# A change to a kernel

A Trainium2 kernel in Tile for eight cores. Each change is traced through the code before it is run; then its result is given, and at the end why.

## The inputs

From the reference program:

~~~python
D_MODEL = 1024
BATCH = 1
SEQ = 256
DEPTH = 2
HEAD_DIM = 64
ROPE_THETA = 10000.0
Q_BLOCK = 128
NORM_EPS = 1e-6
NEG_INF = -1e30
NSA_HEADS = 8
NSA_GROUPS = 2
NSA_HPG = NSA_HEADS // NSA_GROUPS
CMP_LEN = 32
CMP_STRIDE = 16
CMP_HIDDEN = 256
SEL_LEN = 64
SEL_TOPN = 16
WINDOW = 512
FORCE_SCORE = 1e4
RET_HEADS = 4
RET_QK_DIM = 64
RET_V_DIM = 128
RET_CHUNK = 128
FOX_HEADS = 8
D_FF = 2816
N_EXPERTS = 8
TOP_K = 2
D_FF_EXPERT = 3584
N_DENSE = (DEPTH + 1) // 2
N_MOE = DEPTH // 2
NSA_Q = NSA_HEADS * HEAD_DIM
NSA_KV = NSA_GROUPS * HEAD_DIM
RET_QK = RET_HEADS * RET_QK_DIM
RET_V = RET_HEADS * RET_V_DIM
FOX_W = FOX_HEADS * HEAD_DIM
IN_SPLITS = (NSA_Q, NSA_KV, NSA_KV, NSA_KV, NSA_KV, NSA_KV, NSA_KV, 3 * NSA_HEADS,
             RET_QK, RET_QK, RET_V, RET_V,
             FOX_W, FOX_W, FOX_W, FOX_HEADS,
             3 * D_MODEL)
D_IN = sum(IN_SPLITS)
kernel_name = 'hybrid_nsa_retention_fox_moe_block'
_drawn_inputs = setup_float32
def setup_float32(seed: int = 0) -> dict:
    key = jax.random.key(0)
    keys = iter(jax.random.split(key, 32))
    def nrm(shape, scale):
        return jax.random.normal(next(keys), shape, jnp.float32) * scale
    D = D_MODEL
    L_dh = CMP_LEN * HEAD_DIM
    return {
        'x': nrm((BATCH, SEQ, D), 1.0),
        'c': nrm((BATCH, D), 1.0),
        'ada_w': nrm((DEPTH, D, 6 * D), 0.5 * D ** -0.5),
        'ada_b': nrm((DEPTH, 6 * D), 0.02),
        'norm_mix': 1.0 + nrm((DEPTH, D), 0.02),
        'norm_ffn': 1.0 + nrm((DEPTH, D), 0.02),
        'w_in': nrm((DEPTH, D, D_IN), D ** -0.5),
        'cmp_k_pe': nrm((DEPTH, CMP_LEN, HEAD_DIM), 0.1),
        'cmp_k_w1': nrm((DEPTH, L_dh, CMP_HIDDEN), L_dh ** -0.5),
        'cmp_k_w2': nrm((DEPTH, CMP_HIDDEN, HEAD_DIM), CMP_HIDDEN ** -0.5),
        'cmp_v_pe': nrm((DEPTH, CMP_LEN, HEAD_DIM), 0.1),
        'cmp_v_w1': nrm((DEPTH, L_dh, CMP_HIDDEN), L_dh ** -0.5),
        'cmp_v_w2': nrm((DEPTH, CMP_HIDDEN, HEAD_DIM), CMP_HIDDEN ** -0.5),
        'fox_f_bias': 3.0 + nrm((DEPTH, FOX_HEADS), 0.5),
        'w_read_nsa': nrm((DEPTH, NSA_Q, D), NSA_Q ** -0.5),
        'w_read_ret': nrm((DEPTH, RET_V, D), RET_V ** -0.5),
        'w_read_fox': nrm((DEPTH, FOX_W, D), FOX_W ** -0.5),
        'w_out': nrm((DEPTH, D, D), D ** -0.5),
        'ffn_w1': nrm((N_DENSE, D, D_FF), D ** -0.5),
        'ffn_w3': nrm((N_DENSE, D, D_FF), D ** -0.5),
        'ffn_w2': nrm((N_DENSE, D_FF, D), D_FF ** -0.5),
        'router_w': nrm((N_MOE, D, N_EXPERTS), D ** -0.5),
        'moe_w1': nrm((N_MOE, N_EXPERTS, D, D_FF_EXPERT), D ** -0.5),
        'moe_w3': nrm((N_MOE, N_EXPERTS, D, D_FF_EXPERT), D ** -0.5),
        'moe_w2': nrm((N_MOE, N_EXPERTS, D_FF_EXPERT, D), D_FF_EXPERT ** -0.5),
        'final_norm': 1.0 + nrm((D,), 0.02),
    }
def setup_float32(seed=0):
    import zlib
    import numpy as np
    out = dict(_drawn_inputs(seed))
    spreads = {}
    factors = {'norm_mix': 4.91,
     'norm_ffn': 3.58,
     'cmp_k_pe': 8.0,
     'cmp_k_w2': 2.843,
     'cmp_v_pe': 6.912,
     'final_norm': 2.804}
    for name, (base, spread) in spreads.items():
        noise = np.random.default_rng([zlib.crc32(name.encode()), seed]).standard_normal(out[name].shape)
        drawn = base * np.exp(spread * noise) if base else spread * noise
        out[name] = __import__('jax').numpy.asarray(drawn.astype(out[name].dtype))
    for name, factor in factors.items():
        out[name] = (out[name] * factor).astype(out[name].dtype)
    return out
def setup_inputs():
    return {k: jnp.asarray(v).astype(jnp.bfloat16) for k, v in setup_float32(0).items()}
~~~

## The kernel

This version passes the check below. Parts that the changes do not touch are left out, as marked.

~~~python
import math
import numpy as np
import ml_dtypes
import concourse.bass as bass
from concourse import mybir
BF = mybir.dt.bfloat16
F32 = mybir.dt.float32
H = mybir.dt.float16
U16 = mybir.dt.uint16
ALU = mybir.AluOpType
ACTF = mybir.ActivationFunctionType
AX = mybir.AxisListType
AXES = ("core_a", "core_b", "hbm")
GROUPS = [list(range(8))]
EPS = 1e-6
NEG = -1e30
TMW = 352
CAP = 96
NX = 2
NCH = 14
PW = 262
def input_shard_spec():
# ... lines 23 to 44 left out
def _tables():
# ... lines 46 to 66 left out
    ang = np.arange(256, dtype=np.float64)[None, :] * np.tile(inv, 4)[:, None]
# ... lines 68 to 86 left out
def kernel(tc, ins, outs):
    nc = tc.nc
    pe, dve, act, pool, sp = nc.tensor, nc.vector, nc.scalar, nc.gpsimd, nc.sync
    T = {k: nc.inline_tensor(v, name="tab_" + k) for k, v in _tables().items()}
    pid = nc.partition_id()
    SYNC = mybir.DependencyInfo(mybir.DependencyClass.Sync, mybir.DependencyReason.DATA)
    ORDERED = {pe.engine, dve.engine, act.engine}
    with (
        tc.sbuf_pool(name="cst", bufs=1) as cp,
        tc.sbuf_pool(name="acts", bufs=1) as ap,
        tc.sbuf_pool(name="tmp", bufs=1) as tp,
        tc.sbuf_pool(name="arena", bufs=1) as rp,
        tc.psum_pool(name="ps", bufs=8) as pp,
    ):
        _cnt = [0]
        _chain = []
        pace = [2400]
        def load(out, in_, k=None):
# ... lines 105 to 113 left out
            for a in range(k1):
                y = slice(a * sh[1] // k1, (a + 1) * sh[1] // k1)
                for b in range(k2):
                    o_, i_ = out, in_
                    if k2 > 1:
                        z = slice(b * sh[2] // k2, (b + 1) * sh[2] // k2)
                        o_, i_ = out[:, y, z], in_[:, y, z]
                    elif k1 > 1:
# ... lines 122 to 125 left out
                    for j, tj in reversed(_chain):
                        if acc >= pace[0]:
                            tc.add_manual_dep(i.ins, j.ins.name, SYNC, reason="pace")
# ... lines 129 to 131 left out
        CB = 12288
        OFF = {"ada": 0, "f13": CB, "f2": 23552}
# ... lines 134 to 138 left out
        RING = (o_ + 31) // 32 * 32
        assert RING >= 5 * CB
        def wt(nm, shape, l):
            return rp.tile(shape, BF, name=f"{nm}_{l}", offset=OFF[nm])
        def PS(dt=F32):
            _cnt[0] += 1
            w = 512 if dt == F32 else 1024
            return pp.tile([128, w], dt, name=f"ps{_cnt[0]}", tag="ps")
        def mm(out, lhsT, rhs, start, stop):
            return pe.matmul(out, lhsT=lhsT, rhs=rhs, start=start, stop=stop)
        def warm(n, after=None):
            p = PS()
            for _ in range(n):
                if after is None:
                    mm(p[:, 0:256], identb, identb_t[:, 2:4, :], True, True)
                else:
                    mm(p[:, 0:256], identb, after, True, True)
        def tt_(name="t"):
            return tp.tile([128, 257], F32, name=name, tag="t", bufs=4)
        def rab(name="rab"):
            return tp.tile([128, 256], F32, name=name, tag="rab", bufs=4)
        rows = cp.tile([32, 128], BF, name="rows")
        rowp = cp.tile([64, 128], BF, name="rowp")
        ada = [None, None]
        def load_ada(l):
            w = wt("ada", [128, 8, 768], l)
            for h in range(2):
                load(
                    w[:, :, h * 384 : (h + 1) * 384],
                    ins["ada_w"][l, :, h * 384 : (h + 1) * 384].rearrange("(k p) f -> p k f", p=128),
                    None if l else 1,
                )
            ada[l] = w
        load_ada(0)
        act.dma_start(out=rows[0:8, :], in_=ins["c"][0, :].rearrange("(k p) -> k p", p=128))
        identb_t = cp.tile([128, 4, 128], BF, name="cbt")
# ... lines 175 to 180 left out
        xs = cp.tile([128, 2, 128], BF, name="xs")
        act.dma_start(out=xs[:], in_=ins["x"][0].rearrange("(j p) d -> p j d", p=128))
        colsb = cp.tile([128, 64], BF, name="colsb")
        nhalf = cp.tile([128, 2], F32, name="nhalf")
        pool.memset(nhalf[:], -0.5)
        tanh0 = cp.tile([128, 2], F32, name="tanh0")
        act.activation(tanh0[:], nhalf[:], ACTF.Tanh)
        identf = cp.tile([128, 128], F32, name="identf")
        identh_t = cp.tile([128, 128], H, name="identh")
        identh = identh_t[:]
        Rmf = cp.tile([128, 128], F32, name="Rmf")
        cs = cp.tile([128, 4, 256], F32, name="cs")
        U = cp.tile([128, 256], H, name="U")
        iota1 = cp.tile([128, 256], H, name="iota1")
        cmt = cp.tile([128, 2, 16], F32, name="cm")
        dec = cp.tile([128, 256], F32, name="dec")
        fb = cp.tile([128, 2], BF, name="fb")
        rw = cp.tile([128, 8], BF, name="rw")
        def load_tables():
            load(cs[:, 0:2], T["cs"][:, :, :])
            pool.tensor_copy(cs[0:64, 2:4], cs[0:64, 0:2])
            pool.memset(cs[64:128, 2], 1.0)
            pool.memset(cs[64:128, 3], 0.0)
            load(Rmf[:], T["Rm"][:, :])
        def load_tables2():
            load(cmt[:], T["cm"][:, :, :])
            load(identh_t[:], T["ch"][:, :])
            load(U[:], T["U"][:, :])
            for l in range(2):
                for q, nm in enumerate(("cmp_k_pe", "cmp_v_pe")):
                    b = l * 32 + q * 16
                    load(rowp[b : b + 16, :], ins[nm][l].rearrange("(j h) d -> j (h d)", h=2))
            load(fb[:], ins["fox_f_bias"][:, :].rearrange("l o -> o l").to_broadcast([128, 2]))
            load(dec[:], T["dec"][bass.ds(pid * 128, 128), :])
        zero = cp.tile([1, 128], BF, name="zero")
        pool.memset(zero[:], 0.0)
        rt = PS(BF)
        pe.transpose(rt[:, 0:25], rows[0:25, :], identb[0:25, 0:25])
        cols = cp.tile([128, 25], F32, name="cols")
# ... lines 220 to 223 left out
        xT = ap.tile([128, 256], F32, name="xT", tag="xT", bufs=2)
        dve.tensor_copy(xT[:], xp[:, 0:256])
        th = tp.tile([128, 8], F32, name="thc")
        act.activation(th[:], cols[:, 0:8], ACTF.Tanh, scale=0.5)
        sc2 = tp.tile([128, 8], F32, name="sc2")
        dve.scalar_tensor_tensor(sc2[:], in0=th[:], scalar=1.0, in1=cols[:, 0:8], op0=ALU.add, op1=ALU.mult)
        scb = cp.tile([128, 8], H, name="scb")
        dve.tensor_scalar(scb[:], in0=sc2[:], scalar1=0.5, scalar2=None, op0=ALU.mult)
        _ag = [0]
        def allgather(mine, w, pool_=None, tag=None, bufs=1):
            _ag[0] += 1
            ev = (pool_ or ap).tile([128, 8, w], H, name=f"ev{_ag[0]}", tag=tag or f"ev{_ag[0]}", bufs=bufs)
            with tc.collective(replica_groups=GROUPS, shared_outs=[ev[:]], sems=1) as cc:
                (recv,) = cc.sems
                inc = cc.remote_dma_broadcast_einops(
                    ev[:].bitcast(U16), mine.bitcast(U16), remote_sem=recv, repeat="R p f -> S p R f"
                )
                cc.wait_inc(recv, inc, acquire=[ev[:]])
            return ev
        mods, shs = [None, None], [None, None]
        def mod_mm(l, mine):
            w = ada[l]
            p = PS()
            for j in range(6):
                for k in range(8):
                    mm(p[:, j : j + 1], w[:, k, j * 128 : (j + 1) * 128], scb[:, k : k + 1], k == 0, k == 7)
            dve.tensor_tensor(mine.bitcast(F32), in0=p[:, 0:6], in1=cols[:, 8 + 6 * l : 14 + 6 * l], op=ALU.add)
        def mod_fin(l, ev):
            g = cp.tile([128, 48], F32, name="modg")
            dve.tensor_copy(g[:].rearrange("p (r c) -> p r c", c=6), ev.bitcast(F32))
            m = cp.tile([128, 8], F32, name=f"mod{l}")
            dve.tensor_copy(m[:, 0:6], g[:].rearrange("p (j s) -> p j s", s=8)[:, :, bass.ds(pid, 1)].rearrange("p j o -> p (j o)"))
# ... lines 256 to 259 left out
            sh = cp.tile([128, 2, 8], H, name=f"sh{l}")
            dve.tensor_copy(sh[:, 0, :], g[:, 0:8])
            dve.tensor_tensor(sh[:, 1, :], in0=g[:, 0:8], in1=sh[:, 0, :], op=ALU.subtract)
            sh2 = cp.tile([128, 8], F32, name=f"shf{l}")
            dve.tensor_copy(sh2[:], g[:, 24:32])
            mods[l], shs[l] = m, (sh, sh2)
        modp = cp.tile([128, 12], H, name="modp")
        mod_mm(0, modp[:])
        mod_fin(0, allgather(modp[:], 12, cp)[:])
        last = [None]
        def send_x(x, gsc, sh, low=False, route=False):
            w = PW + 48 if route else PW + 258 if low else PW
            pay = ap.tile([128, w], H, name=f"pay{_ag[0]}", tag="pay")
            sq = tp.tile([128, 256], BF, name="sq")
            act.activation(sq[:], x[:], ACTF.Square, scale=1.0 / 32)
            dve.tensor_scalar(pay[:, 0:256], in0=x[:], scalar1=gsc, scalar2=None, op0=ALU.mult)
            if route:
                yl = tp.tile([128, 258], H, name="yl")
                dve.scalar_tensor_tensor(yl[:, 0:256], in0=x[:], scalar=gsc, in1=pay[:, 0:256], op0=ALU.mult, op1=ALU.subtract)
            elif low:
                dve.scalar_tensor_tensor(pay[:, PW : PW + 256], in0=x[:], scalar=gsc, in1=pay[:, 0:256], op0=ALU.mult, op1=ALU.subtract)
            if sh is not None:
                pool.tensor_copy(pay[:, 256:257], sh)
                if route:
                    pool.tensor_tensor(yl[:, 256:257], in0=sh, in1=pay[:, 256:257], op=ALU.subtract)
                elif low:
                    pool.tensor_tensor(pay[:, PW + 256 : PW + 257], in0=sh, in1=pay[:, 256:257], op=ALU.subtract)
                    pool.memset(pay[:, PW + 257 : PW + 258], 0.0)
            else:
                pool.memset(pay[:, 256:257], 0.0)
            pool.memset(pay[:, 257:258], 0.0)
            p = PS()
            for j in range(2):
                mm(p[:, j : j + 1], sq[:, j * 128 : (j + 1) * 128], onesb[:, 0:1], True, True)
            dve.tensor_scalar(pay[:, 258:262].bitcast(F32), in0=p[:, 0:2], scalar1=EPS / 8, scalar2=None, op0=ALU.add)
            if route:
                p = PS()
                for j in range(3):
                    for q, y in enumerate((pay, yl)):
                        c = slice(j * 128, (j + 1) * 128)
                        mm(p[:, j * 8 : j * 8 + 8], y[:, c] if j < 2 else y[:, 256:257].to_broadcast([128, 128]), rw[:], q == 0, q == 1)
                act.copy(pay[:, PW : PW + 48].bitcast(F32), p[:, 0:24])
            last[0] = pay
            return allgather(pay[:], w, tag="evx" if low and not route else "evo")
        def get_rstd(ev):
            ss = tp.tile([128, 2], F32, name="ss")
            dve.tensor_reduce(
                ss[:], in_=ev[:, :, 258:262].bitcast(F32).rearrange("p r j -> p j r"), axis=AX.X, op=ALU.add
            )
            r = tp.tile([128, 2], F32, name="rstd", bufs=2)
            pool.tensor_tensor(r[:], in0=ss[:], in1=nhalf[:], op=ALU.pow)
            return r
        def rstd_row(r):
            p = PS()
            for j in range(2):
                mm(p[:, j * 128 : (j + 1) * 128], r[:, j : j + 1].to_broadcast([128, 128]), identf[:], True, True)
            rx = tp.tile([128, 257], F32, name="rx")
            pool.memset(rx[:, 256:257], 1.0)
            act.copy(rx[:, 0:256], p[:, 0:256])
            return rx
        W = {}
        def load_in(l):
# ... lines 322 to 324 left out
            def new(nm, n):
                W[nm] = wt(nm, [128, 8, n], l)
                return W[nm]
            def ld(w, c, s, n):
                load(w[:, :, c : c + n], src[l, :, s].rearrange("(k p) f -> p k f", p=128))
# ... lines 330 to 338 left out
            w = new("TM", TMW)
            ld(w, 320, slice(1280, 1304), 24)
            ld(w, 344, slice(4376, 4384), 8)
            ld(w, 0, bass.ds(896 + g64, 64), 64)
            ld(w, 64, bass.ds(1152 + g64, 64), 64)
# ... lines 344 to 382 left out
        def mixing(l, ev, x, m):
            w = dict(W)
            sh = shs[l][0]
            TM = w["TM"]
            def wcol(nm, c=0):
                return lambda k: w[nm][:, k, c : c + 128]
            def proj(lhs, low=False, lo=0):
                p = PS()
                for k in range(8):
                    mm(p[lo:128, 0:257], lhs(k), ev[:, k, 0:257], k == 0, k == 7 and not low)
                if low:
                    for k in range(8):
                        mm(p[lo:128, 0:257], lhs(k), ev[:, k, PW : PW + 257], False, k == 7)
                return p
            def evac(p, rx, lo=0):
                t = tt_()
                dve.tensor_tensor(t[lo:128], in0=p[lo:128, 0:257], in1=rx[lo:128], op=ALU.mult)
                return t
            half = bass.ds((pid % 2) * 128, 128)
            def tmbias():
                bp = PS()
                for k in range(8):
                    mm(bp[:, 0:TMW], sh[:, 0, k : k + 1].to_broadcast([128, 128]), TM[:, k, :], k == 0, False)
                    mm(bp[:, 320:TMW], sh[:, 1, k : k + 1].to_broadcast([128, 128]), TM[:, k, 320:TMW], False, k == 7)
                b = tp.tile([128, TMW], F32, name="btm")
                act.copy(b[:], bp[:, 0:TMW])
                return b
            r = get_rstd(ev)
            vt = ap.tile([128, 2, 320], H, name=f"vt{l}", tag="vt")
            zg = tp.tile([128, 2, 32], F32, name="zg")
            def tmproj(j):
                p = PS()
                for k in range(8):
                    mm(p[:, 0:TMW], ev[:, k, j * 128 : (j + 1) * 128], TM[:, k, :], k == 0, False)
                    mm(p[:, 320:TMW], ev[:, k, PW + j * 128 : PW + (j + 1) * 128], TM[:, k, 320:TMW], False, k == 7)
                return p
            def zgate(j, p):
                dve.scalar_tensor_tensor(
                    zg[:, j, :], in0=p[:, 320:352], scalar=r[:, j : j + 1], in1=bias_tm[:, 320:352], op0=ALU.mult, op1=ALU.add
                )
            def vtok(j, p):
                dve.scalar_tensor_tensor(
                    vt[:, j, :], in0=p[:, 0:320], scalar=r[:, j : j + 1], in1=bias_tm[:, 0:320], op0=ALU.mult, op1=ALU.add
                )
            def rot(t, z):
                p = PS()
                mm(p[z, 0:257], Rmf[z, z], t[z, :], True, True)
                return p
            def rope_a(t, c, z):
                a = rab("ra")
                act.activation(a[z], t[z, 0:256], ACTF.Identity, bias=t[z, 256:257])
                pool.tensor_tensor(a[z], in0=a[z], in1=cs[z, c, :], op=ALU.mult)
                return a
            def rope_s(p, z):
                rbs = tp.tile([128, 1], F32, name="rbs", bufs=2)
                act.copy(rbs[z], p[z, 256:257])
                return rbs
            def rope_b(p, rbs, c, z):
                b = rab("rb")
                dve.scalar_tensor_tensor(b[z], in0=p[z, 0:256], scalar=rbs[z], in1=cs[z, c + 1, :], op0=ALU.add, op1=ALU.mult)
                return b
            def rope_o(a, b, nm, eng, z):
                o = tp.tile([128, 256], F32, name="q" + nm)
                eng.tensor_tensor(o[z], in0=a[z], in1=b[z], op=ALU.add)
                return o
            al, hi_ = slice(0, 128), slice(64, 128)
            def split(dst, src, n):
                dve.tensor_copy(dst[:, :, 0:n], src)
                dve.tensor_tensor(dst[:, :, n : 2 * n], in0=src, in1=dst[:, :, 0:n], op=ALU.subtract)
            def pairs(src, h0, nm, eng):
                x2 = tp.tile([128, 2, 256], H, name="x2" + nm)
                z = slice(h0, h0 + 64)
                o0, o1 = slice(0, 64), slice(64, 128)
                own, oth = (o0, o1) if h0 == 0 else (o1, o0)
                so, st_ = (0, 1) if h0 == 0 else (1, 0)
# ... lines 458 to 462 left out
                else:
                    eng.tensor_tensor(x2[oth, 1, 1:256], in0=src[z, 1:256], in1=x2[own, 0, 0:255], op=ALU.subtract)
                    first = tp.tile([128, 1], H, name="first")
# ... lines 466 to 468 left out
            def hid_bias():
                p = PS()
                for q in range(2):
                    o_ = l * 32 + q * 16
                    for j in range(16):
                        mm(p[q * 64 : q * 64 + 64, 0:1], w["kv1"][:, q, j, :], colsb[:, o_ + j : o_ + j + 1], j == 0, j == 15)
                b = tp.tile([128, 1], F32, name="hbias")
                act.copy(b[:], p[:, 0:1])
                return b
            def hid_mm(h, x2, q):
                for j in range(16):
                    mm(h[q * 64 : q * 64 + 64, 0:30], w["kv1"][:, q, j, :], x2[:, :, 2 * j : 2 * j + 225 : 16], j == 0, j == 15)
            def hid_a(h, hb_):
                lo = tp.tile([128, 15], F32, name="cl")
                act.copy(lo[:], h[:, 15:30])
                hv = tp.tile([128, 15], F32, name="ch")
                dve.scalar_tensor_tensor(hv[:], in0=h[:, 0:15], scalar=hb_[:], in1=lo[:], op0=ALU.add, op1=ALU.add)
                t = tp.tile([128, 15], F32, name="ct")
                act.activation(t[:], hv[:], ACTF.Tanh, scale=0.5)
                return hv, t
            def hid_b(hv, t):
                u = tp.tile([128, 15], F32, name="cu")
                dve.scalar_tensor_tensor(u[:], in0=t[:], scalar=1.0, in1=hv[:], op0=ALU.add, op1=ALU.mult)
                s = tp.tile([128, 30], H, name="cs")
                dve.tensor_scalar(s[:, 0:15], in0=u[:], scalar1=0.5, scalar2=None, op0=ALU.mult)
                dve.scalar_tensor_tensor(s[:, 15:30], in0=u[:], scalar=0.5, in1=s[:, 0:15], op0=ALU.mult, op1=ALU.subtract)
                return allgather(s[:], 30, tp, "evc")
            def scores(q, k, fox=False):
                S = PS()
                mm(S[:, 0:128], q[:, 0:128], k[:, 0:128], True, False)
                mm(S[:, 128:384], q[:, 128:256], k[:, 0:256], False, False)
                if fox:
                    for h in range(2):
                        mm(S[:, 0:128], lneg[:, h, 0:1].to_broadcast([128, 128]), U[:, 0:128], False, False)
                        mm(S[:, 128:384], lneg[:, h, 0:1].to_broadcast([128, 128]), U[:, 0:256], False, False)
                        mm(S[:, 256:384], lneg[:, h, 1:2].to_broadcast([128, 128]), U[:, 0:128], False, False)
                mm(S[:, 0:128], identb, cmask, False, False)
                mm(S[:, 256:384], identb, cmask, False, True)
                return S
            def smax(S):
                mx = tp.tile([128, 2], F32, name="mx", bufs=2)
                dve.reduce_max(mx[:, 0:1], in_=S[:, 0:128], axis=AX.X)
                dve.reduce_max(mx[:, 1:2], in_=S[:, 128:384], axis=AX.X)
                nm = tp.tile([128, 2], F32, name="nm", bufs=2)
                dve.tensor_scalar(nm[:], in0=mx[:], scalar1=-0.125, scalar2=None, op0=ALU.mult)
                return nm
            def sexp(S, nm):
                P = tp.tile([128, 384], H, name="P", bufs=3)
                sm = tp.tile([128, 2], F32, name="sm", bufs=3)
                act.activation(P[:, 0:128], S[:, 0:128], ACTF.Exp, bias=nm[:, 0:1], scale=0.125, accum_out=sm[:, 0:1])
                act.activation(P[:, 128:384], S[:, 128:384], ACTF.Exp, bias=nm[:, 1:2], scale=0.125, accum_out=sm[:, 1:2])
                return P, sm
            def diag(sm, g, eng=dve):
                rc = tp.tile([128, 2], F32, name="rc", bufs=2)
                dve.reciprocal(rc[:], sm[:])
                if g is not None:
                    rg_ = tp.tile([128, 2], F32, name="rgt", bufs=2)
                    eng.tensor_tensor(rg_[:], in0=rc[:], in1=gate[:, :, g], op=ALU.mult)
                    rc = rg_
                D = tp.tile([128, 2, 128], H, name="D", bufs=2)
                for j in range(2):
                    eng.tensor_scalar(D[:, j, :], in0=identh, scalar1=rc[:, j : j + 1], scalar2=None, op0=ALU.mult)
                return D
            def ptrans(P, D):
                PT = PS()
                mm(PT[:, 0:128], P[:, 0:128], D[:, 0, :], True, True)
                mm(PT[:, 128:256], P[:, 128:256], D[:, 1, :], True, True)
                mm(PT[:, 256:384], P[:, 256:384], D[:, 1, :], True, True)
                return PT
            def ptcopy(PT):
                pt = tp.tile([128, 384], H, name="pt", bufs=2)
                act.copy(pt[:], PT[:, 0:384])
                return pt
            def values(pt, v, O, first, last):
                mm(O[:, 0:256], v[:, 0, :], pt[:, 0:256], first, False)
                mm(O[:, 128:256], v[:, 1, :], pt[:, 256:384], False, last)
# ... lines 545 to 565 left out
            bk = pairs(kv, 0, "k", dve)
            bv = pairs(kv, 64, "v", pool)
            sA = rope_s(rA, al)
            zgate(0, pT0)
# ... lines 570 to 592 left out
            fz = tp.tile([128, 2], F32, name="fz")
# ... lines 594 to 596 left out
            fabs = tp.tile([128, 2], F32, name="fabs")
            dve.scalar_tensor_tensor(fabs[:], in0=fz[:], scalar=-1.0, in1=fz[:], op0=ALU.mult, op1=ALU.max)
            gz = tp.tile([128, 2, 3], F32, name="gz")
# ... lines 600 to 602 left out
            gth = tp.tile([128, 2, 3], F32, name="gth")
            fe = tp.tile([128, 2], F32, name="fe")
            act.activation(fe[:], fabs[:], ACTF.Exp, scale=-1.0)
            act.activation(gth[:], gz[:], ACTF.Tanh, scale=0.5)
            fl = tp.tile([128, 2], F32, name="fl")
            act.activation(fl[:], fe[:], ACTF.Ln, bias=1.0)
            fmin = tp.tile([128, 2], F32, name="fmin")
            dve.tensor_scalar(fmin[:], in0=fz[:], scalar1=0.0, scalar2=None, op0=ALU.min)
# ... lines 611 to 616 left out
            aE = tp.tile([128, 128], F32, name="aE")
# ... lines 618 to 620 left out
            fd = tp.tile([128, 2], F32, name="fd")
            dve.tensor_tensor(fd[:], in0=fl[:], in1=fmin[:], op=ALU.subtract)
            ln8 = tp.tile([128, 2], F32, name="ln8")
            dve.tensor_scalar(ln8[:], in0=fd[:], scalar1=8.0, scalar2=None, op0=ALU.mult)
            lneg = tp.tile([128, 2, 2], H, name="lneg")
            dve.tensor_copy(lneg[:, 0, :], ln8[:])
            dve.tensor_tensor(lneg[:, 1, :], in0=ln8[:], in1=lneg[:, 0, :], op=ALU.subtract)
            gate = tp.tile([128, 2, 3], F32, name="gate")
            dve.tensor_scalar(gate[:], in0=gth[:], scalar1=0.5, scalar2=0.5, op0=ALU.mult, op1=ALU.add)
            gate0 = tp.tile([128, 2], F32, name="gate0")
            dve.tensor_tensor(gate0[:], in0=gate[:, :, 0], in1=cmt[:, :, 15], op=ALU.mult)
            Sfox = scores(qA[64:128], kB[64:128], fox=True)
            Dsel = diag(Psel[1], 1, pool)
            tC = evac(pC, rx)
            rC = rot(tC, al)
# ... lines 636 to 644 left out
            bE = tp.tile([128, 128], F32, name="bE")
            dve.scalar_tensor_tensor(bE[hi_], in0=rE[hi_, half], scalar=sE[hi_], in1=cs[hi_, 1, half], op0=ALU.add, op1=ALU.mult)
            qE = tp.tile([128, 128], F32, name="qE")
            dve.tensor_tensor(qE[hi_], in0=aE[hi_], in1=bE[hi_], op=ALU.add)
            pF = proj(wcol("RG"))
            kvg = tp.tile([128, 4, 30], H, name="kvg")
# ... lines 651 to 662 left out
            I = PS()
# ... lines 664 to 666 left out
            kc = tp.tile([64, 15], F32, name="kc")
            dve.tensor_copy(kc[:], kcp[0:64, 0:15])
            tF = evac(pF, rx)
            hb = tp.tile([128, 1], F32, name="hb", bufs=2)
            dve.tensor_scalar(hb[:], in0=tF[:, 256:257], scalar1=0.5, scalar2=None, op0=ALU.mult)
            zF = tp.tile([128, 128], F32, name="zF")
            dve.tensor_scalar(zF[:], in0=tF[:, half], scalar1=0.5, scalar2=hb[:], op0=ALU.mult, op1=ALU.add)
            vc = tp.tile([15, 64], H, name="vc")
            act.copy(vc[:], vcp[0:15, 0:64])
            im = tp.tile([128, 256], H, name="im")
# ... lines 677 to 692 left out
            def gproj(a, b):
                for i in range(a, b):
                    j, k = divmod(i, 8)
                    mm(pM[j][:, 0:257], w["MG"][:, k, j * 128 : j * 128 + 128], ev[:, k, 0:257], k == 0, k == 7)
            gproj(0, 12)
            sc = tp.tile([128, 2, 15], F32, name="sc")
            dve.tensor_tensor(sc[:], in0=Sc[:, 0:32].rearrange("p (j n) -> p j n", n=16)[:, :, 0:15], in1=cmt[:, :, 0:15], op=ALU.add)
            cmx = tp.tile([128, 2], F32, name="cmx")
            dve.reduce_max(cmx[:], in_=sc[:], axis=AX.X)
            sd = tp.tile([128, 2, 15], F32, name="sd")
            dve.tensor_tensor(sd[:], in0=sc[:], in1=cmx[:].unsqueeze(2).to_broadcast([128, 2, 15]), op=ALU.subtract)
            Pc = tp.tile([128, 2, 15], F32, name="Pc")
            act.activation(Pc[:], sd[:], ACTF.Exp, scale=0.125)
            st = tp.tile([128, 6], F32, name="bst")
            dve.bn_stats(st[:], o[:, 0:128])
            mv = tp.tile([128, 2], F32, name="mv")
            dve.bn_aggr(mv[:], st[:])
            ve = tp.tile([128, 1], F32, name="ve")
            dve.tensor_scalar(ve[:], in0=mv[:, 1:2], scalar1=EPS, scalar2=None, op0=ALU.add)
            rs = tp.tile([128, 1], F32, name="rrs")
            pool.tensor_tensor(rs[:], in0=ve[:], in1=nhalf[:, 0:1], op=ALU.pow)
            csm = tp.tile([128, 2], F32, name="csm")
            dve.reduce_sum(csm[:], in_=Pc[:], axis=AX.X)
            crc = tp.tile([128, 2], F32, name="crc")
            dve.reciprocal(crc[:], csm[:])
            crv = tp.tile([128, 2], F32, name="crv")
            dve.tensor_tensor(crv[:], in0=crc[:], in1=gate0[:], op=ALU.mult)
            Pn = tp.tile([128, 2, 15], H, name="Pn")
# ... lines 721 to 724 left out
            ptc = tp.tile([15, 256], H, name="ptc")
            dve.tensor_copy(ptc[:], PTc[0:15, 0:256])
            values(ptwin, vt[:, :, 64:128], On[0:64], False, False)
            pay = ap.tile([128, 384], H, name=f"payo{l}", tag="payo")
            hF = tp.tile([128, 128], F32, name="hF")
            act.copy(pay[64:128, 0:256], Of[64:128, 0:256])
            act.activation(hF[:], zF[:], ACTF.Tanh)
            oc = tp.tile([128, 128], H, name="oc")
            dve.tensor_scalar(oc[:], in0=o[:, 0:128], scalar1=mv[:, 0:1], scalar2=rs[:], op0=ALU.subtract, op1=ALU.mult)
# ... lines 734 to 736 left out
            sF = tp.tile([128, 128], F32, name="sF")
            dve.scalar_tensor_tensor(sF[:], in0=hF[:], scalar=1.0, in1=zF[:], op0=ALU.add, op1=ALU.mult)
            act.copy(pay[0:64, 0:256], On[0:64, 0:256])
            dve.tensor_tensor(pay[:, 256:384], in0=OrT[:, 0:128], in1=sF[:], op=ALU.mult)
            evo = allgather(pay[:], 384, tag="evo")
            gproj(12, 24)
            mg = ap.tile([128, 256], H, name=f"mgd{l}", tag="mgd")
            warm(18)
            G = tp.tile([128, 3, 256], F32, name="G")
            for j in range(3):
                t = evac(pM[j], rx)
                hb = tp.tile([128, 1], F32, name="hb", bufs=2)
                dve.tensor_scalar(hb[:], in0=t[:, 256:257], scalar1=0.5, scalar2=None, op0=ALU.mult)
                act.activation(G[:, j, :], t[:, 0:256], ACTF.Tanh, bias=hb[:], scale=0.5)
                if j:
                    dve.tensor_scalar(G[:, j - 1, :], in0=G[:, j - 1, :], scalar1=0.5, scalar2=0.5, op0=ALU.mult, op1=ALU.add)
# ... lines 753 to 755 left out
            for j, (lo, hi) in enumerate(((0, 64), (0, 0), (64, 128))):
                p = PS()
                if j == 1:
                    for h in range(4):
                        mm(p[:, 0:256], rr_w[:, h, :], evo[:, 2 * h : 2 * h + 2, 256:384], h == 0, h == 3)
                else:
                    for h in range(8):
                        mm(p[:, 0:256], rd[lo:hi, h, :], evo[lo:hi, h, 0:256], h == 0, h == 7)
                q = rab("mgp")
                dve.tensor_tensor(q[:], in0=p[:, 0:256], in1=G[:, j, :], op=ALU.mult)
# ... lines 766 to 769 left out
            dve.tensor_tensor(mg[:, 0:256], in0=s01[:], in1=parts[2][:], op=ALU.add)
            evm = allgather(mg[:], 256, tag="e4", bufs=3)
            warm(24)
            p = PS()
            for k in range(8):
                mm(p[:, 0:256], wo[:, k, :], evm[:, k, 0:256], k == 0, k == 7)
            xn = ap.tile([128, 256], F32, name=f"xm{l}", tag="xT", bufs=2)
# ... lines 777 to 780 left out
        m = mods[0]
        ev = send_x(xT, m[:, 6:7], m[:, 0:1], True)
        f13 = wt("f13", [128, 8, 2, 352], 0)
        for q in range(2):
# ... lines 785 to 789 left out
        for t in range(3):
            n = 128 if t < 2 else 96
            load(f2[0:n, :, t, :], w2v[t * 128 : t * 128 + n])
        with tc.manual_schedule(engines=ORDERED):
            x1 = mixing(0, ev, xT, m)
        ev = send_x(x1, m[:, 7:8], m[:, 3:4])
        load_in(1)
        load_read(1)
# ... lines 798 to 801 left out
        def load_chunk(off, c):
            w1 = rp.tile([128, 2, 8, 256], BF, name=f"mc1_{c}", offset=off)
            w2 = rp.tile([128, 2, 1024], BF, name=f"mc2_{c}", offset=off + 8192)
            for q in range(2):
                load(w1[:, q], w13v[q][:, :, c * 256 : c * 256 + 256])
            load(w2[:], w2m[:, 2 * c : 2 * c + 2, :])
            return w1, w2
        NR = 5
# ... lines 810 to 814 left out
        with tc.manual_schedule(engines=ORDERED):
            warm(22)
            r = get_rstd(ev)
            evu = [ap.tile([128, 8, 268 if t == 2 else 256], H, name=f"evu{t}", tag="e4", bufs=3) for t in range(3)]
            us = [ap.tile([128, 268 if t == 2 else 256], H, name=f"fu{t}") for t in range(3)]
            pool.memset(us[2][96:128], 0.0)
            def fmm(t, q):
                n = 128 if t < 2 else 96
                p = PS()
                for k in range(8):
                    mm(p[0:n, 0:257], f13[:, k, q, t * 128 : t * 128 + n], ev[:, k, 0:257], k == 0, k == 7)
                return p
            def fev(p, n):
                s = tt_("ft")
                dve.tensor_tensor(s[0:n], in0=p[0:n, 0:257], in1=rx[0:n], op=ALU.mult)
                return s
            def ffin(t, n, z, h, s):
                dve.scalar_tensor_tensor(h[0:n], in0=h[0:n], scalar=1.0, in1=z[0:n], op0=ALU.add, op1=ALU.mult)
                dve.scalar_tensor_tensor(us[t][0:n, 0:256], in0=s[0:n, 0:256], scalar=s[0:n, 256:257], in1=h[0:n], op0=ALU.add, op1=ALU.mult)
            pend = None
            for t in range(3):
# ... lines 836 to 840 left out
                hb = tp.tile([128, 1], F32, name="hb", bufs=2)
                dve.tensor_scalar(hb[0:n], in0=s[0:n, 256:257], scalar1=0.5, scalar2=None, op0=ALU.mult)
                z = rab("fz")
                act.activation(z[0:n], s[0:n, 0:256], ACTF.Identity, bias=hb[0:n], scale=0.5)
                h = rab("fh")
                act.activation(h[0:n], z[0:n], ACTF.Tanh)
                if pend is not None:
                    ffin(*pend)
                pend = (t, n, z, h, fev(fmm(t, 1), n))
            ffin(*pend)
            mod_mm(1, us[2][:, 256:268])
            with tc.collective(replica_groups=GROUPS, shared_outs=[e[:] for e in evu], sems=3) as cc:
                incs = [
                    cc.remote_dma_broadcast_einops(
                        e[:].bitcast(U16), u[:].bitcast(U16), remote_sem=sm_, repeat="R p f -> S p R f"
                    )
                    for e, u, sm_ in zip(evu, us, cc.sems)
                ]
                for e, sm_, inc in zip(evu, cc.sems, incs):
                    cc.wait_inc(sm_, inc, acquire=[e[:]])
            warm(12)
            mod_fin(1, evu[2][:, :, 256:268])
# ... lines 863 to 867 left out
            x2 = ap.tile([128, 256], F32, name="x2", tag="xT", bufs=2)
            dve.scalar_tensor_tensor(x2[:], in0=p[:, 0:256], scalar=m[:, 5:6], in1=x1[:], op0=ALU.mult, op1=ALU.add)
        chunks += [load_chunk(slots[NR + 1], NR + 1)]
        m = mods[1]
        ev = send_x(x2, m[:, 6:7], m[:, 0:1], True)
        with tc.manual_schedule(engines=ORDERED):
            x3 = mixing(1, ev, x2, m)
        ev = send_x(x3, m[:, 7:8], m[:, 3:4], True, True)
        chunks += [load_chunk(slots[c], c) for c in range(NR + 2, 9)]
        pace[0] = 4000
        chunks += [load_chunk(slots[9], 9)]
        chunks += [load_chunk(slots[c - 10], c) for c in range(10, NCH)]
        ht = ap.tile([128, 2, 1024], H, name="ht", tag="e4", bufs=3)
        by_hand = tc.manual_schedule(engines=ORDERED)
        by_hand.__enter__()
        warm(32)
        for j in range(2):
            p = PS(H)
            for k in range(8):
                pe.transpose(p[:, k * 128 : (k + 1) * 128], ev[:, k, j * 128 : (j + 1) * 128], identh)
            act.copy(ht[:, j, :], p[:])
        warm(8)
        r = get_rstd(ev)
        lsum = tp.tile([128, 24], F32, name="lsum")
        dve.tensor_reduce(lsum[:], in_=ev[:, :, PW : PW + 48].bitcast(F32).rearrange("p r j -> p j r"), axis=AX.X, op=ALU.add)
        gw = tp.tile([128, 2], F32, name="gw")
        mk = tp.tile([128, 2], H, name="mk")
        mkf = tp.tile([128, 2], F32, name="mkf")
        lgs, m8s = ([tp.tile([128, 8], F32, name=nm, bufs=2) for j in range(2)] for nm in ("lg", "m8"))
        for j in range(2):
            lg = lgs[j]
            dve.scalar_tensor_tensor(
                lg[:], in0=lsum[:, j * 8 : j * 8 + 8], scalar=r[:, j : j + 1], in1=lsum[:, 16:24], op0=ALU.mult, op1=ALU.add
            )
            m8 = m8s[j]
            dve.max(m8[:], lg[:])
            own = lg[:, bass.ds(pid, 1)]
            dve.tensor_tensor(mkf[:, j : j + 1], in0=own, in1=m8[:, 1:2], op=ALU.is_ge)
        dve.tensor_copy(mk[:], mkf[:])
        mr = tp.tile([128, 2], F32, name="mr")
        dve.tensor_tensor(mr[:], in0=mkf[:], in1=r[:], op=ALU.mult)
        pc = PS()
        mm(pc[:, 0:1], U[:, 0:128], mk[:, 0:1], True, True)
        mm(pc[:, 1:2], U[:, 128:256], mk[:, 0:1], True, False)
        mm(pc[:, 1:2], U[:, 0:128], mk[:, 1:2], False, True)
        mm(pc[:, 2:3], U[:, 128:256], mk[:, 0:1], True, False)
        mm(pc[:, 2:3], U[:, 128:256], mk[:, 1:2], False, True)
        def clear(n, acc):
            for d in range(2):
                mm(acc[d][:, 0 : 4 * n], zero[0:1], identb_t[0:1, :, 0:n], True, False)
        acc = [PS(), PS()]
        clear(CAP, acc)
        pos = tp.tile([128, 3], F32, name="pos")
        dve.tensor_copy(pos[:], pc[:, 0:3])
        cnti = tp.tile([128, 1], mybir.dt.int32, name="cnti")
        dve.tensor_copy(cnti[:], pos[:, 2:3])
        sh2 = shs[1][1]
        part_t = ap.tile([128, 2, 8, 128], H, name="part", tag="e4", bufs=3)
        part = [part_t[:, j] for j in range(2)]
        def gather(s0, n):
            def onehot(f):
                sel = tp.tile([128, 2, CAP], H, name="sel", tag="sel", bufs=2)
                for j in range(2):
                    dve.tensor_scalar(
                        sel[:, j, 0:n], in0=iota1[:, bass.ds(s0, n)], scalar1=pos[:, j : j + 1], scalar2=f[:, j : j + 1],
                        op0=ALU.is_equal, op1=ALU.mult,
                    )
                return sel
            sel = onehot(mr)
            hg = tp.tile([128, 8, CAP], H, name="hg", tag="hg")
            for q in range(2):
                p = PS()
                for k in range(4):
                    for j in range(2):
                        kk = 4 * q + k
                        mm(p[:, k * n : (k + 1) * n], ht[:, j, kk * 128 : (kk + 1) * 128], sel[:, j, 0:n], j == 0, j == 1)
                dve.tensor_tensor(
                    hg[:, 4 * q : 4 * q + 4, 0:n],
                    in0=p[:, 0 : 4 * n].rearrange("p (k n) -> p k n", n=n),
                    in1=sh2[:, 4 * q : 4 * q + 4].unsqueeze(2).to_broadcast([128, 4, n]),
                    op=ALU.add,
                )
            return hg, onehot(mkf)
        def gated(sel, n):
            sp_ = PS()
            for j in range(2):
                mm(sp_[0:n, j * 128 : (j + 1) * 128], sel[:, j, 0:n], Dg[:, j, :], True, True)
            sg = tp.tile([128, 256], H, name="sg", tag="sg")
            act.copy(sg[0:n], sp_[0:n, 0:256])
            return sg
        def up(n, hg, w1):
            p = PS()
            for q in range(2):
                for t in range(2):
                    o_ = (2 * q + t) * n
                    for k in range(8):
                        mm(p[:, o_ : o_ + n], w1[:, q, k, t * 128 : t * 128 + 128], hg[:, k, 0:n], k == 0, k == 7)
            h = tp.tile([128, 2 * CAP], F32, name="eh", tag="eh", bufs=2)
            act.activation(h[:, 0 : 2 * n], p[:, 0 : 2 * n], ACTF.Silu)
            u = tp.tile([128, 2, CAP], H, name="eu", tag="eu", bufs=2)
            dve.tensor_tensor(
                u[:, :, 0:n], in0=p[:, 2 * n : 4 * n].rearrange("p (t n) -> p t n", n=n),
                in1=h[:, 0 : 2 * n].rearrange("p (t n) -> p t n", n=n), op=ALU.mult,
            )
            return u
        def down(n, acc, u, w2, last):
            for k in range(8):
                o_ = acc[k // 4][:, (k % 4) * n : (k % 4) * n + n]
                for t in range(2):
                    mm(o_, w2[:, t, k * 128 : (k + 1) * 128], u[:, t, 0:n], False, last and t == 1 and k % 4 == 3)
        def scatter(n, sg, acc, first):
            od = tp.tile([128, 2, 4 * CAP], H, name="od", tag="hg")
            act.copy(od[:, 0, 0 : 4 * n], acc[0][:, 0 : 4 * n])
            dve.tensor_copy(od[:, 1, 0 : 4 * n], acc[1][:, 0 : 4 * n])
            ob = ap.tile([128, 1024], H, name="ob", tag="evo")
            for q in range(2):
                p = PS(H)
                for k in range(4):
                    pe.transpose(p[0:n, k * 128 : (k + 1) * 128], od[:, q, k * n : (k + 1) * n], identh)
                if q == 0:
                    act.copy(ob[0:n, 0:512], p[0:n, 0:512])
                else:
                    dve.tensor_copy(ob[0:n, 512:1024], p[0:n, 0:512])
            for q in range(4):
                p = PS()
                j = q // 2
                for k in range(4):
                    kk = 4 * (q % 2) + k
                    mm(p[:, k * 128 : (k + 1) * 128], ob[0:n, kk * 128 : (kk + 1) * 128], sg[0:n, j * 128 : (j + 1) * 128], True, True)
                dst = part[j][:, 4 * (q % 2) : 4 * (q % 2) + 4, :]
                src = p[:].rearrange("p (k c) -> p k c", k=4)
                if not first:
                    dve.tensor_tensor(dst, in0=src, in1=dst, op=ALU.add)
                elif q % 2 == 0:
                    act.copy(dst, src)
                else:
                    dve.tensor_copy(dst, src)
        hg, sel = gather(0, CAP)
        warm(2)
        for j in range(2):
            lg, m8 = lgs[j], m8s[j]
            own = lg[:, bass.ds(pid, 1)]
            dd = tp.tile([128, 2], F32, name="dd", bufs=2)
            dve.tensor_tensor(dd[:, 0:1], in0=own, in1=m8[:, 0:1], op=ALU.subtract)
            dve.tensor_tensor(dd[:, 1:2], in0=m8[:, 1:2], in1=m8[:, 0:1], op=ALU.subtract)
            ee = tp.tile([128, 2], F32, name="ee", bufs=2)
            act.activation(ee[:], dd[:], ACTF.Exp)
            de = tp.tile([128, 1], F32, name="de", bufs=2)
            dve.tensor_scalar(de[:], in0=ee[:, 1:2], scalar1=1.0, scalar2=None, op0=ALU.add)
            r8 = tp.tile([128, 1], F32, name="r8", bufs=2)
            dve.reciprocal(r8[:], de[:])
            em = tp.tile([128, 1], F32, name="em", bufs=2)
            dve.tensor_tensor(em[:], in0=ee[:, 0:1], in1=mkf[:, j : j + 1], op=ALU.mult)
            dve.tensor_tensor(gw[:, j : j + 1], in0=em[:], in1=r8[:], op=ALU.mult)
        Dg = tp.tile([128, 2, 128], H, name="Dg")
        for j in range(2):
            dve.tensor_scalar(Dg[:, j, :], in0=identh, scalar1=gw[:, j : j + 1], scalar2=None, op0=ALU.mult)
        x3s = ap.tile([128, 2, 256], H, name="x3s")
        pool.tensor_copy(x3s[:, 0, :], x3[:])
        pool.tensor_tensor(x3s[:, 1, :], in0=x3[:], in1=x3s[:, 0, :], op=ALU.subtract)
        Dg2 = tp.tile([128, 128], H, name="Dg2")
        pool.tensor_scalar(Dg2[:], in0=identh, scalar1=m[:, 5:6], scalar2=None, op0=ALU.mult)
        prev = None
        for c in range(NCH):
            u = up(CAP, hg, chunks[c][0])
            if prev is not None:
                down(CAP, acc, prev[0], prev[1], False)
            if c == 0:
                by_hand.__exit__(None, None, None)
            if c == 2:
                sg = gated(sel, CAP)
                fp_ = PS()
                mm(fp_[:, 0:128], cols[:, 24:25].to_broadcast([128, 128]), identf[:], True, True)
                fnb = tp.tile([128, 128], F32, name="fnb")
                act.copy(fnb[:], fp_[:, 0:128])
            prev = (u, chunks[c][1])
        down(CAP, acc, prev[0], prev[1], True)
        scatter(CAP, sg, acc, True)
        warm(10, part[0][:, 0:2, :])
        count = nc.values_load(cnti[0:1, 0:1], min_val=0, max_val=256)
        with tc.If(count > CAP):
            n = (256 - CAP) // NX
            with tc.For_i(0, NX, 1) as b:
                hg, sel = gather(b * n + CAP, n)
                sg = gated(sel, n)
                accx = rp.tile([128, 2, 512], F32, name="accx", offset=slots[4])
                pool.memset(accx[:], 0.0)
                with tc.For_i(0, NCH, 1) as i:
                    w1 = rp.tile([128, 2, 8, 256], BF, name="mx1", offset=slots[0])
                    w2 = rp.tile([128, 2, 1024], BF, name="mx2", offset=slots[0] + 8192)
                    for q in range(2):
                        sp.dma_start(out=w1[:, q], in_=w13v[q][:, :, bass.ds(i * 256, 256)])
                    sp.dma_start(out=w2[:], in_=w2m[:, bass.ds(i * 2, 2), :])
                    accp = [PS(), PS()]
                    clear(n, accp)
                    down(n, accp, up(n, hg, w1), w2, True)
                    for d in range(2):
                        dve.tensor_tensor(accx[:, d, 0 : 4 * n], in0=accp[d][:, 0 : 4 * n], in1=accx[:, d, 0 : 4 * n], op=ALU.add)
                scatter(n, sg, [accx[:, d] for d in range(2)], False)
        red_t = ap.tile([128, 2, 8, 128], H, name="red", tag="e4", bufs=3)
        red = [red_t[:, j] for j in range(2)]
        with tc.collective(replica_groups=GROUPS, shared_outs=[e for e in red], sems=2) as cc:
            incs = [
                cc.remote_dma_broadcast_einops(red[j], part[j], remote_sem=cc.sems[j], rearrange="R P S F -> S P R F")
                for j in range(2)
            ]
            for j in range(2):
                cc.wait_inc(cc.sems[j], incs[j], acquire=[red[j]])
        fin = [PS(), PS()]
        for j in range(2):
            for q in range(2):
                mm(fin[j][:, 0:128], x3s[:, q, j * 128 : (j + 1) * 128], identh, q == 0, False)
        warm(6)
        sums = tp.tile([128, 2], F32, name="sums")
        pay = ap.tile([128, 260], H, name="payf", tag="pay")
        for j in range(2):
            jc = slice(j * 128, (j + 1) * 128)
            p = fin[j][:, 0:128]
            for k in range(8):
                mm(p, red[j][:, k, :], Dg2[:], False, k == 7)
            sq = tp.tile([128, 128], F32, name="sqf", tag="sq")
            act.activation(sq[:], p, ACTF.Square, scale=1.0 / 32, accum_out=sums[:, j : j + 1])
            dve.tensor_tensor(pay[:, jc], in0=p, in1=fnb[:], op=ALU.mult)
        dve.tensor_scalar(
            pay[:, 256:260].bitcast(F32), in0=sums[:], scalar1=EPS / 8, scalar2=None, op0=ALU.add
        )
        ev = allgather(pay[:], 260, tag="evo")
        ss = tp.tile([128, 2], F32, name="ss")
        dve.tensor_reduce(ss[:], in_=ev[:, :, 256:260].bitcast(F32).rearrange("p r j -> p j r"), axis=AX.X, op=ALU.add)
        r = tp.tile([128, 2], F32, name="rstd", bufs=2)
        pool.tensor_tensor(r[:], in0=ss[:], in1=nhalf[:], op=ALU.pow)
        o = ap.tile([128, 2, 1024], BF, name="o", tag="evx")
        for j in range(2):
            ov = o[:, j, :].rearrange("p (r d) -> p r d", r=8)
            iv = ev[:, :, j * 128 : (j + 1) * 128]
            act.activation(ov[:, 0:3], iv[:, 0:3], ACTF.Copy, scale=r[:, j : j + 1])
            dve.tensor_scalar(ov[:, 3:8], in0=iv[:, 3:8], scalar1=r[:, j : j + 1], scalar2=None, op0=ALU.mult)
            (sp, act)[j].dma_start(out=outs[0][0, j * 128 : (j + 1) * 128, :], in_=o[:, j, :])
~~~

## The check

Each version is built for the chip and then run in the instruction-level simulator with its race detector on. The run must end, and the outputs must be finite and agree with the reference within bounds. A version can fail by a data race, a semaphore race, a deadlock, NaN or inf, wrong values, a read of memory that it has not written, or a refusal by the build. The simulator fills memory that was never written with NaN and refuses most reads of bytes that still belong to an earlier tile. Tile gives a tile its slot at its first write; tiles of one tag take their slots in the order in which the code first writes them, while other ready work may be reordered; a deadlock over slots is found when the kernel is built.

## Change 1, to the kernel above

~~~diff
--- before.py
+++ after.py
@@ -1079,27 +1079,35 @@
                 mm(fin[j][:, 0:128], x3s[:, q, j * 128 : (j + 1) * 128], identh, q == 0, False)
         warm(6)
         sums = tp.tile([128, 2], F32, name="sums")
-        pay = ap.tile([128, 260], H, name="payf", tag="pay")
+        pay = ap.tile([128, 2, 130], H, name="payf", tag="pay")
         for j in range(2):
-            jc = slice(j * 128, (j + 1) * 128)
             p = fin[j][:, 0:128]
             for k in range(8):
                 mm(p, red[j][:, k, :], Dg2[:], False, k == 7)
             sq = tp.tile([128, 128], F32, name="sqf", tag="sq")
             act.activation(sq[:], p, ACTF.Square, scale=1.0 / 32, accum_out=sums[:, j : j + 1])
-            dve.tensor_tensor(pay[:, jc], in0=p, in1=fnb[:], op=ALU.mult)
-        dve.tensor_scalar(
-            pay[:, 256:260].bitcast(F32), in0=sums[:], scalar1=EPS / 8, scalar2=None, op0=ALU.add
-        )
-        ev = allgather(pay[:], 260, tag="evo")
-        ss = tp.tile([128, 2], F32, name="ss")
-        dve.tensor_reduce(ss[:], in_=ev[:, :, 256:260].bitcast(F32).rearrange("p r j -> p j r"), axis=AX.X, op=ALU.add)
-        r = tp.tile([128, 2], F32, name="rstd", bufs=2)
-        pool.tensor_tensor(r[:], in0=ss[:], in1=nhalf[:], op=ALU.pow)
+            dve.tensor_tensor(pay[:, j, 0:128], in0=p, in1=fnb[:], op=ALU.mult)
+            dve.tensor_scalar(
+                pay[:, j, 128:130].bitcast(F32), in0=sums[:, j : j + 1], scalar1=EPS / 8, scalar2=None, op0=ALU.add
+            )
+        ev = ap.tile([128, 2, 8, 130], H, name="evf", tag="evo")
+        with tc.collective(replica_groups=GROUPS, shared_outs=[ev[:, j] for j in range(2)], sems=2) as cc:
+            incs = [
+                cc.remote_dma_broadcast_einops(
+                    ev[:, j].bitcast(U16), pay[:, j].bitcast(U16), remote_sem=cc.sems[j], repeat="R p f -> S p R f"
+                )
+                for j in range(2)
+            ]
+            for j in range(2):
+                cc.wait_inc(cc.sems[j], incs[j], acquire=[ev[:, j]])
         o = ap.tile([128, 2, 1024], BF, name="o", tag="evx")
         for j in range(2):
+            ss = tp.tile([128, 1], F32, name="ss", bufs=2)
+            dve.tensor_reduce(ss[:], in_=ev[:, j, :, 128:130].bitcast(F32).rearrange("p r j -> p j r"), axis=AX.X, op=ALU.add)
+            r = tp.tile([128, 1], F32, name="rf", bufs=2)
+            pool.tensor_tensor(r[:], in0=ss[:], in1=nhalf[:, 0:1], op=ALU.pow)
             ov = o[:, j, :].rearrange("p (r d) -> p r d", r=8)
-            iv = ev[:, :, j * 128 : (j + 1) * 128]
-            act.activation(ov[:, 0:3], iv[:, 0:3], ACTF.Copy, scale=r[:, j : j + 1])
-            dve.tensor_scalar(ov[:, 3:8], in0=iv[:, 3:8], scalar1=r[:, j : j + 1], scalar2=None, op0=ALU.mult)
+            iv = ev[:, j, :, 0:128]
+            act.activation(ov[:, 0:3], iv[:, 0:3], ACTF.Copy, scale=r[:])
+            dve.tensor_scalar(ov[:, 3:8], in0=iv[:, 3:8], scalar1=r[:], scalar2=None, op0=ALU.mult)
             (sp, act)[j].dma_start(out=outs[0][0, j * 128 : (j + 1) * 128, :], in_=o[:, j, :])
~~~

### Trace

**1. The hunk, line by line.**
- `pay` goes from `[128, 260]` to `[128, 2, 130]` half floats, still `tag="pay"`, and `jc` is removed.
- The product is written to `pay[:, j, 0:128]`. The sum-of-squares write moves into the loop, one column at a time, to `pay[:, j, 128:130]`.
- `allgather(pay[:], 260, tag="evo")` becomes a tile `ev` `[128, 2, 8, 130]`, tag `evo`, with an open-coded collective of two broadcasts and two semaphores.
- `ss` becomes `[128, 1]` with `bufs=2`, inside the loop. `r` becomes tile `rf`, `[128, 1]`, `bufs=2`.
- `iv`, the ACT scale and the DVE scalar take the new indices.

**2. Sizes and slots.** `pay` takes 2·130·2 = 520 bytes per partition, as 260·2 did. `ev` takes 2·8·130·2 = 4160 bytes, equal to 8·260·2. The `evo` tag already holds `allgather(pay[:], 384, tag="evo")`, which is 8·384·2 = 6144 bytes, so the slot does not grow. The `pay` tag already held `PW + 258` = 520 halves = 1040 bytes. The growth is the small `rf` tag and perhaps one more `ss` slot, a few tens of bytes. No total can be formed from the printed lines.

**3. Is the packed float32 aligned and fully written?** For j=0, `pay[:, 0, 128:130]` starts at byte 256. For j=1, the start is (130+128)·2 = 516 = 4·129. The Trainium skill's SBUF page asks that an operand start at a multiple of its element size, and both do. Bitcasting two halves gives one float32, matching `sums[:, j : j + 1]`, one wide. Halves 0 to 127 come from the product and 128 to 129 from the sum. For both j that covers all 130, so the broadcast sends no unwritten byte.

**4. Does `sums` get read before it is written?** For j=0, `act.activation(sq[:], p, ..., accum_out=sums[:, j : j + 1])` writes column 0. The new DVE `tensor_scalar` reads column 0 only, and Tile orders that read after the write. For j=1, ACT writes column 1, which may overlap in time with the DVE read of column 0, but the bytes are different. The earlier single read needed both columns; the removed dependency of half 0 on column 1 protected nothing, because half 0 no longer contains column 1's value. The constant `EPS / 8` is still added once per core and per row.

**5. PSUM around the moved instruction.** `p = fin[j][:, 0:128]` is read by ACT for the square and by DVE for the product, each bank in its own tile from `PS()`. The new DVE instruction between product 0 and product 1 reads SBUF `sums`, not PSUM. Bank `fin[0]` is finished with `k == 7` before its readers, and PE then accumulates in `fin[1]`, another bank. Same-bank reads by ACT and DVE are ordered by Tile's bank tracking. No new PSUM access appears.

**6. The broadcasts: shapes.** `ev[:, j]` is `[128, 8, 130]` and `pay[:, j]` is `[128, 130]`. These are the ranks that `repeat="R p f -> S p R f"` had from `allgather` with `[128, 8, w]` and `[128, w]`. `bitcast(U16)` keeps a 2-byte width. The partition step is one row of the tensor in dim 0, and later dims stay inside the row: j·1040 halves plus r·130 plus f, with the last at 1040+910+129 = 2079 of 2080. Nothing leaves the tile or steps partitions outside dim 0.

**7. Can one half be sent before it is ready, or overwritten while being sent?** Broadcast 0 reads bytes 0 to 259 of `pay`, written by two DVE instructions of trip 0. Trip 1 writes bytes 260 to 519. These are disjoint, so even an early send of half 0 meets no write. Broadcast 1 depends on trip 1's writes. `pay` is not written again afterwards.

**8. Do the semaphores mix?** `sems=2` gives one per half. Broadcast 0 increments `cc.sems[0]` and its wait is `cc.wait_inc(cc.sems[0], incs[0], acquire=[ev[:, 0]])`; half 1 uses `cc.sems[1]`. No increment of half 1 can meet the wait of half 0. The DMA page warns of two in-flight DMAs sharing one semaphore, and here each has its own. All eight cores run the same two waits after issuing both sends, so no core waits before sending and no cycle closes.

**9. Remote writes into `ev` against the slot's former tile.** The last `evo` tile before it is `ob`, written in `scatter` and read there by matmuls. The tile `ev` is first written by this collective, whose `shared_outs` names both halves and hence every byte. Could a peer's write land while this core still reads `ob`? This core's `part` depends on those matmuls, and every peer's `red` waits for this core's `part`; every peer's `pay` is computed from its `red`. So any peer's broadcast follows this core's `ob` reads, even in the `tc.If` branch, through the `red` collective's waits.

**10. Does a short row disturb a neighbour?** Rows are 260 bytes and lie next to those of other senders. The DMA page notes read-modify-write below 512 bytes, listed as a line-rate matter. The `evc` gather sends `[128, 30]` halves, 60-byte rows placed beside each other, so adjacent short rows are already part of the values that this kernel computes. Rows at r and r+1 share no byte.

**11. The receive side.** `ev[:, j, :, 128:130].bitcast(F32)` has r stride 65 floats and start 64 or 584 floats, all whole. It is `[128, 8, 1]`, rearranged to `[128, 1, 8]`; reducing X leaves `[128, 1]` for `ss`. The eight addends are the eight cores' partial sums, each with EPS/8, so the total is mean plus EPS. The scaling 1/32 squared is 1/1024, right for `D_MODEL`. `pool.tensor_tensor(r[:], in0=ss[:], in1=nhalf[:, 0:1], op=ALU.pow)` has matching `[128, 1]` operands in SBUF, the form used for `rs`; `nhalf` was set over both columns.

**12. Is `ss` with `bufs=2` a problem?** In `get_rstd` a tile of the same name is made with the default count. Other repeated tags keep one count, such as `hb` and `rstd`, so this mixture is new on the printed lines. Counted as slots: with one, trip 1's reduce waits for trip 0's Pool read of `ss`, which depends only on that reduce, so no cycle arises. With two, both proceed. `get_rstd`'s `ss` was read long before. Whether the builder objects to differing counts is not shown.

**13. Final scaling and output.** `iv` is `[128, 8, 128]`. `ov[:, 0:3]` goes to ACT and `ov[:, 3:8]` to DVE, covering all eight ranks. The scale `r[:]` is a per-partition fp32 pointer, legal on both. `rf` has two slots for two trips. The output DMA for j reads `o[:, j, :]` after both writers. `jc` has no later use in the printed tail, and row 128·j plus p maps to trip j as before.

**14. Weighing.** No step followed to a failure. The riskiest new access is the peers' write into two halves of `ev`, closed by the separate `cc.wait_inc(cc.sems[j], incs[j], acquire=[ev[:, j]])` and the chain through `red`. The remaining doubt is the mixed buffer count on `ss`, which the printed lines do not make a fault. The forecast is a pass.

Verdict before the run: it passes the check (chance of passing: 86 in 100).

### Result

The version was refused by the build.

~~~text
AssertionError: In a pool, same tags must have the same bufs, align_bytes and offset, but bufs 2 != 1 or align_bytes 32 != 32 or offset None != None for ss
~~~

## Trying a fix

Steps 12 and 14 of the trace named this fault and left it open. The message compares the new `ss` in pool `tmp`, bufs 2, with the 1 that `get_rstd` gives its `ss` by default; alignment 32 and offset None agree. A repair can give the per-half tile a tag of its own.

~~~diff
--- before.py
+++ after.py
@@ -1103,5 +1103,5 @@
         o = ap.tile([128, 2, 1024], BF, name="o", tag="evx")
         for j in range(2):
-            ss = tp.tile([128, 1], F32, name="ss", bufs=2)
+            ss = tp.tile([128, 1], F32, name="ssf", bufs=2)
             dve.tensor_reduce(ss[:], in_=ev[:, j, :, 128:130].bitcast(F32).rearrange("p r j -> p j r"), axis=AX.X, op=ALU.add)
             r = tp.tile([128, 1], F32, name="rf", bufs=2)
~~~

The name `ssf` occurs nowhere else in the printed lines, so `get_rstd` keeps its single slot and the two trips get two of their own. The cost is two small padded slots in `tmp`, beside those of `rf`, and no space total can be formed from the printed lines. The refusal came before any run, so the split collective and its two receive waits are still unproven. The trace found them sound, and a pass is expected. Chance of passing: 86 in 100.

The patched version passed the check.

The passing run confirms that the tag conflict was the only thing between this version and a pass, and that the split collective gives right values in the simulator; the patched version was not run on a chip. The patch cures the fault and adds no order. It gives up nothing of the change, both `bufs=2` stay, and the printed lines show no second place to mend.

## Why change 1 failed

The rule is the builder's and stands in its message: within a pool, all tiles of one tag must have the same `bufs`, `align_bytes` and `offset`. For the two `ss` tiles here, where no `tag` is given, `name=` serves as the tag. Before the change the tail's `ss` gave no `bufs`, so it took the pool's default, as the one in `get_rstd` does.

On a chip. The build refuses this version, so no program exists and nothing reaches a chip.

The trace in hindsight. Step 12 went wrong. It found the very pair, saw that "this mixture is new on the printed lines", then tested it only as a slot deadlock and left it with "Whether the builder objects to differing counts is not shown." Step 14 carried that open doubt into a pass.

The printed code offered strong evidence: `rstd` carries `bufs=2` both in `get_rstd` and at the old tail, every printed `hb` carries `bufs=2`, the printed tiles tagged `xT` repeat `bufs=2`, and those tagged `e4` repeat `bufs=3`. The change itself renamed the two-slot `rstd` to `rf` but kept the name `ss`.

Step 10's comparison is loose: the `evc` gather only shows that short rows give right values in the simulator. Step 8's last sentence is wrong about the waits: by default `cc.wait_inc` executes nothing and holds no engine, and this core's later accesses to the buffer in `acquire=` wait for the count. Its conclusion that no cycle closes stands, because neither send needs a half of `ev` to have arrived. Step 9's chain falls short for half 0: a peer's half 0 is computed from `red[0]` alone, which needs only `part[0]`, while the matmuls for `part[1]` read `ob` as well, so that chain does not put those reads before the peer's write. A collective also has ready signals, which its peers wait for, and step 9 leaves them out.

To carry over. When a change gives a tile another `bufs`, `align_bytes` or `offset`, or another name or tag, search the same pool for every other tile of that tag and compare all three, the pool's default count included: the builder refuses a tag on which they differ.
